# A change to a kernel

A Trainium2 kernel in Tile for eight cores. Each change is traced through the code before it is run; then its result is given, and at the end why.

## The inputs

From the reference program:

~~~python
D_MODEL = 1024
BATCH = 1
SEQ = 512
DEPTH = 2
GRID_W = 64
CTX_LEN = 256
N_MIXERS = 2
N_ATTN_LAYERS = (DEPTH + 1) // 2
N_SSM_LAYERS = DEPTH // 2
HEAD_DIM = 128
N_HEADS = D_MODEL // HEAD_DIM
N_KV_HEADS = 2
KV_REP = N_HEADS // N_KV_HEADS
Q_BLOCK = 128
ROPE_THETA = 10000.0
SSM_GROUP = 16
SSM_GROUPS = D_MODEL // SSM_GROUP
SSM_STATE = 64
STEP_MIN = 1e-3
STEP_MAX = 1e-1
D_FF = 2816
CONV_W = 3
N_MOD = 6
EPS = 1e-6
kernel_name = "hybrid_attn_s5_convffn_dit"
~~~

The reference program's inputs, by name, type and shape, before any split over the cores:

~~~text
x: bfloat16 [1, 512, 1024]
c: bfloat16 [1, 1024]
ctx: bfloat16 [1, 256, 1024]
c_ctx: bfloat16 [1024]
w_mod: bfloat16 [2, 1024, 6144]
b_mod: bfloat16 [2, 6144]
g_pre_mix: bfloat16 [2, 1024]
g_post_mix: bfloat16 [2, 1024]
g_pre_ffn: bfloat16 [2, 1024]
g_post_ffn: bfloat16 [2, 1024]
w_qkv: bfloat16 [1, 1024, 1536]
q_norm_g: bfloat16 [1, 128]
k_norm_g: bfloat16 [1, 128]
w_o: bfloat16 [1, 1024, 1024]
ssm_lambda_re: bfloat16 [1, 2, 64, 64]
ssm_lambda_im: bfloat16 [1, 2, 64, 64]
ssm_log_step: bfloat16 [1, 2, 64]
ssm_b_re: bfloat16 [1, 2, 64, 64, 16]
ssm_b_im: bfloat16 [1, 2, 64, 64, 16]
ssm_c_re: bfloat16 [1, 2, 64, 16, 64]
ssm_c_im: bfloat16 [1, 2, 64, 16, 64]
ssm_d: bfloat16 [1, 1024]
w_glu_a: bfloat16 [1, 1024, 1024]
w_glu_b: bfloat16 [1, 1024, 1024]
w_up: bfloat16 [2, 1024, 5632]
conv_w: bfloat16 [2, 3, 5632]
conv_b: bfloat16 [2, 5632]
w_down: bfloat16 [2, 2816, 1024]
~~~

## The kernel

This version passes the check below. Parts that the changes do not touch are left out, as marked.

~~~python
import math
import numpy as np
import concourse.bass as bass
from concourse import mybir
F32 = mybir.dt.float32
F16 = mybir.dt.float16
BF = mybir.dt.bfloat16
I32 = mybir.dt.int32
ACT = mybir.ActivationFunctionType
ALU = mybir.AluOpType
AX = mybir.AxisListType
GROUPS = [list(range(8))]
CORES = ("core_a", "core_b", "hbm")
EPS = 1e-6
KT = 8
NCTX, NLAT = 32, 64
FW = (128, 128, 96)
CTX, LAT = 0, 1
NS = (NCTX, NLAT)
# ... lines 20 to 34 left out
def _consts():
    f16 = np.float16
    ident = np.eye(128, dtype=f16)
# ... lines 38 to 48 left out
    ang = np.concatenate([row[:, None] * freq, col[:, None] * freq], axis=-1).T
# ... lines 50 to 54 left out
    c32 = np.concatenate([np.tile(pf[None], (64, 1)), np.tile(pb[None], (64, 1))]).astype(np.float32)
    return np.ascontiguousarray(c16), np.ascontiguousarray(c32)
class K:
    def __init__(self, tc, ins, out):
        self.tc, self.nc, self.ins, self.out = tc, tc.nc, ins, out
        self.uid = 0
        self.ut = {}
        self.pl, self.uid_mm = None, 0
# ... lines 63 to 67 left out
    def table(self, name):
        self.nc.scalar.preload_act_table_set(name)
    def act(self, out, in_, func, **kw):
        return self.nc.scalar.activation(out, in_, func, **kw)
    def t(self, shape, dt, name, tag=None, pool=None, **kw):
        self.uid += 1
        pool = pool or self.sb
        return pool.tile(shape, dt, name=f"{name}_{self.uid}", tag=tag or f"{name}_{self.uid}", **kw)
    def rt(self, shape, dt, tag, pool=None):
        self.uid += 1
        return (pool or self.rot_pool).tile(shape, dt, name=f"{tag}_{self.uid}", tag=tag, bufs=2)
    def e2(self, shape, dt):
        self.uid += 1
        return self.E.tile(shape, dt, name=f"e2_{self.uid}", tag="e2", bufs=4)
    def ps(self):
        self.uid += 1
        if self.pl is not None and self.uid_mm % 7 >= 3:
            p = self.pl.tile([128, 512], F32, name=f"mx_{self.uid}", tag="mx", bufs=4)
        else:
            p = self.pp.tile([128, 512], F32, name=f"mm_{self.uid}", tag="mm", bufs=3)
        self.uid_mm += 1
        return p
    def ps2(self):
        self.uid += 1
        return self.pe.tile([128, 1024], F32, name=f"pair_{self.uid}", tag="pair", bufs=2)
    def psx(self):
        self.uid += 1
        return self.pp.tile([128, 512], F32, name=f"pre_{self.uid}", tag="pre", bufs=1)
    def psk(self):
        return self.psx() if self.pl is None else self.ps()
    def fill(self, n):
        for _ in range(n):
            if next(self.gen, None) is None:
                break
# ... lines 102 to 108 left out
    def send(self, cc, i, out, in_, kind):
# ... lines 110 to 112 left out
    def warm(self, n):
        p = self.psx()
        for _ in range(n):
            self.nc.tensor.matmul(p[:], lhsT=self.ones[:], rhs=self.wtile[:], start=True, stop=True)
    def allgather(self, out, in_):
        self.coll(out, in_, "repeat", "R p f -> S p R f")
    def alltoall(self, out, in_):
        self.coll(out, in_, "rearrange", "R p S f -> S p R f")
    def evac(self, i, out, in_):
        if i % 2 == 0:
            return self.nc.vector.tensor_copy(out, in_)
        return self.act(out, in_, ACT.Identity)
    def run(self):
        tc, nc = self.tc, self.nc
        E = mybir.EngineType
        with tc.sbuf_pool(name="sb", bufs=1) as self.sb, tc.sbuf_pool(name="rot", bufs=2) as self.rot_pool, \
                tc.psum_pool(name="pp", bufs=1) as self.pp, \
                tc.manual_schedule(engines={E.PE, E.DVE, E.Activation, E.SP, E.Pool}):
          with tc.sbuf_pool(name="early", bufs=1) as self.E, tc.psum_pool(name="pe", bufs=1) as self.pe:
            self.setup()
# ... lines 133 to 165 stand in the diff
                self.ffn_end(0, s)
            self.table("silu_and_others")
            self.ssm()
            self.table("natural_log_exp_and_others")
# ... lines 170 to 176 stand in the diff
            self.ffn_end(1, LAT)
    def drain(self, g):
        for _ in g:
            pass
    def load(self, out, in_, gate=None, eng=None):
        d = (eng or self.nc.sync).dma_start(out=out, in_=in_)
        if gate is not None:
            self.sync(d, gate)
        return d
    def setup(self):
        nc, ins, t = self.nc, self.ins, self.t
        self.pid = pid = nc.sync.partition_id()
        n16, n32 = _consts()
        k16, k32 = nc.inline_tensor(n16, name="k16"), nc.inline_tensor(n32, name="k32")
        self.H = H = (slice(0, 64), slice(64, 128))
        aq, gq = nc.scalar, nc.gpsimd
# ... lines 193 to 197 left out
        for i, v in enumerate((EPS, 16 * EPS, math.pi / 2)):
            nc.vector.memset(self.eps[:, i:i + 1], v)
        self.cvec = t([128, 2], BF, "cvec")
        self.load(self.cvec[:, 0:1], ins["c_ctx"].rearrange("(p f) -> p f", f=1), eng=aq)
        self.load(self.cvec[:, 1:2], ins["c"].rearrange("o (p f) -> p (o f)", f=1), eng=aq)
        wm0 = self.wm0 = t([128, 6144], BF, "wm0", tag="wm")
        self.load(wm0[:, 0:2048], ins["w_mod"][0][:, 0:2048])
        self.lst = t([128, 8], BF, "lst")
        self.lam = t([128, 2, 8], BF, "lam")
        self.c32 = t([128, n32.shape[1]], F32, "c32", pool=self.E)
        for d in range(2):
            self.load(self.lst[H[d], :], ins["ssm_log_step"][0][d:d + 1, :].to_broadcast([64, 8]), eng=gq)
# ... lines 210 to 222 stand in the diff
        for j, nm in enumerate(("g_pre_mix", "g_post_mix", "g_pre_ffn", "g_post_ffn")):
            self.load(vr2[16 * j:16 * j + 16, :], ins[nm].rearrange("l (k p) -> (l k) p", p=128))
        for j, nm in enumerate(("q_norm_g", "k_norm_g", "ssm_d")):
            self.load(vr2[64 + j:65 + j, :], ins[nm][:, :])
        self.ident, self.rotm, self.perm = (self.c16[:, a:b] for a, b in ((0, 128), (128, 256), (256, 352)))
        self.rope = t([128, 1024], F16, "rope", pool=self.E)
        self.cos, self.sin = self.rope[:, 0:512], self.rope[:, 512:1024]
        self.k16 = k16
        self.vr1, self.vr2 = vr1, vr2
    def columns_mm(self):
        nc = self.nc
        p = self.pcol = self.ps()
        nc.tensor.matmul(p[:, 0:96], lhsT=self.vr1[:], rhs=self.ident[0:96, 0:96], start=True, stop=True)
        nc.tensor.matmul(p[:, 128:195], lhsT=self.vr2[:], rhs=self.ident[0:67, 0:67], start=True, stop=True)
    def columns_copy(self):
# ... lines 238 to 242 left out
        self.gq = t([128, 2], F32, "gq")
        nc.vector.tensor_scalar(self.gq[:, 0:1], self.gT[:, 64:65], 128 ** -0.5, None, ALU.mult)
        nc.vector.tensor_copy(self.gq[:, 1:2], self.gT[:, 65:66])
        self.gd = self.gT[:, 66:67]
    def g(self, kind, l):
        o = 16 * kind + 8 * l
        return self.gT[:, o:o + 8]
    def load_qk(self, gate):
        ins, t, pid = self.ins, self.t, self.pid
        self.wqkv = t([128, KT, 3, 128], BF, "wqkv", pool=self.E)
        wq = ins["w_qkv"][0].rearrange("(k p) n -> p k n", p=128)
        kv = (pid // 4) * 128
        for i, o in ((1, kv + 1024), (0, pid * 128)):
            self.load(self.wqkv[:, :, i, :], wq[:, :, bass.ds(o, 128)], gate)
        H = self.H
        for i in range(2):
            for d in range(2):
                self.load(self.raw[H[d], i], ins[("ssm_b_re", "ssm_b_im")[i]][0][d].rearrange("g n c -> n g c"), gate)
                self.load(self.crow[:, i, d, :], ins[("ssm_c_re", "ssm_c_im")[i]][0][d].rearrange("g c n -> (g c) n"), gate)
    def bulk(self, gate):
        nc, ins, t, pid, H = self.nc, self.ins, self.t, self.pid, self.H
        wq = ins["w_qkv"][0].rearrange("(k p) n -> p k n", p=128)
        self.load(self.wqkv[:, :, 2, :], wq[:, :, bass.ds((pid // 4) * 128 + 1280, 128)], gate)
        self.load(self.rope[:], self.k16[:, 352:], gate)
        self.load(self.wm0[:, 2048:6144], ins["w_mod"][0][:, 2048:6144], gate)
        self.wo_w = t([128, 8, 1024], BF, "wo", tag="w16")
        src = ins["w_o"][0].rearrange("(k p) n -> p k n", p=128)
        for h in range(2):
            self.load(self.wo_w[:, 4 * h:4 * h + 4], src[:, 4 * h:4 * h + 4], gate)
        self.wu, self.wd = [], []
        self.load_ffn(0, gate)
        self.wm1 = self.t([128, 6144], BF, "wm1", tag="wm")
        self.load(self.wm1[:], self.ins["w_mod"][1], gate)
        self.vr3 = vr3 = t([48, 128], BF, "vr3", pool=self.E)
        nc.vector.memset(vr3[:], 0.0)
        for h in range(2):
            for ft in range(3):
                o, b, w = pid * 352 + (2816 * h + 128 * ft), 24 * h + 8 * ft, FW[ft]
                self.load(vr3[b:b + 6, 0:w], ins["conv_w"].rearrange("l t f -> (l t) f")[:, bass.ds(o, w)], gate)
                self.load(vr3[b + 6:b + 8, 0:w], ins["conv_b"][:, bass.ds(o, w)], gate)
    def load_ffn(self, l, gate):
        ins, t, pid = self.ins, self.t, self.pid
# ... lines 285 to 299 left out
    def entry(self):
        nc, t, H = self.nc, self.t, self.H
        V = nc.vector
# ... lines 303 to 305 left out
        self.G, self.S, self.PM = {}, {}, {}
        self.ev = [None, None]
        self.table("silu_and_others")
        silu = self.silu = t([128, 2], F16, "silu")
        self.act(silu[:], self.cvec[:], ACT.Silu)
        self.table("natural_log_exp_and_others")
        dt = t([128, 8], F32, "dt", pool=self.E)
        W = t([128, 3, 8], F32, "ssw", pool=self.E)
        self.warm(8)
# ... lines 315 to 321 stand in the diff
            p = self.ps()
            o = (64, 0)[s]
            for k in range(KT):
# ... lines 325 to 345 stand in the diff
        with self.block([self.ev[0][:], self.ev[1][:]]) as cc:
            for s in range(2):
                n = NS[s]
                v3 = lambda a: a.rearrange("p (k n) -> p k n", n=n)
                bk = lambda a: a[:, s, :].unsqueeze(2).to_broadcast([128, KT, n])
                h = t([128, KT, n], F16, "h", tag="h%d" % s, bufs=2)
# ... lines 352 to 381 stand in the diff
        pv = p[:, 0:(m1 - m0) * 16].rearrange("p (c s) -> p c s", s=2)
        for c in range((m1 - m0) * 8):
            o = (m0 * 8 + c) * 128
            nc.tensor.matmul(pv[:, c, :], lhsT=wm[:, o:o + 128], rhs=self.silu[:], start=True, stop=True)
        self.pend = (l, m0, m1, pv)
    def mod_send(self):
        nc, t = self.nc, self.t
        l, m0, m1, pv = self.pend
        nm = m1 - m0
        mine = t([128, 2, nm * 8], F32, "modp")
        cp = nc.vector.tensor_copy(mine[:], pv.rearrange("p c s -> p s c"))
        every = t([128, 8, 2 * nm * 8], F32, "mode", tag="mode")
        self.allgather(every[:], mine[:].rearrange("p s c -> p (s c)"))
        self.pend = (l, m0, m1, every)
        return cp
    def mod_finish(self):
        nc, t = self.nc, self.t
        l, m0, m1, every = self.pend
        nm = m1 - m0
        red = t([128, 2, nm, 8], F32, "modr")
        nc.vector.reduce_sum(red[:].rearrange("p s m k -> p (s m k)"), every[:].rearrange("p r f -> p f r"), axis=AX.X)
        for s in range(2):
            nc.vector.tensor_add(self.modT[:, l, s, m0:m1, :], red[:, s], self.bT[:, l, m0:m1, :])
        if m0 <= 1 < m1:
            self.pre_vec(l, 0)
        if m0 <= 4 < m1:
            self.pre_vec(l, 1)
        for i, m in ((0, 2), (1, 5)):
            if m0 <= m < m1:
                pm = self.PM[l, i] = t([128, 2, 8], F32, "PM")
                for s in range(2):
                    nc.vector.tensor_mul(pm[:, s], self.modT[:, l, s, m, :], self.g(1 + 2 * i, l))
# ... lines 414 to 418 left out
        self.S[l, i] = self.modT[:, l, :, 3 * i, :]
    def rsqrt(self, out, in_, scale, eps=0):
        P = in_.shape[0]
# ... lines 422 to 425 left out
    def qkv(self):
        nc, t = self.nc, self.t
        self.qT, self.kT = [None, None], [None, None]
        self.v = t([128, 6, 128], BF, "v", pool=self.E)
        def proj(s, which, p):
            n = NS[s]
            ev = self.ev[s][:].rearrange("p r (k n) -> p r k n", n=n)
            for k in range(KT):
                i = nc.tensor.matmul(p[:, 0:8 * n].rearrange("p (r n) -> p r n", n=n), lhsT=self.wqkv[:, k, which, :], rhs=ev[:, :, k, :], start=(k == 0), stop=(k == KT - 1))
            return i
        vt = t([128, 768], BF, "vt", pool=self.E)
        def values(s):
            p = self.ps()
# ... lines 439 to 446 stand in the diff
                self.evac(1 if a else 0, self.v[:, a:b, :].rearrange("p a b -> p (a b)"), p[:, 0:128 * (b - a)])
        def square(p):
            sq = self.rt([128, 512], BF, "sq", self.E)
            self.act(sq[:], p, ACT.Square)
            return sq
        def stat(sq):
            p2 = self.ps()
            nc.tensor.matmul(p2[:], lhsT=self.ones[:], rhs=sq[:], start=True, stop=True)
            rb = self.e2([128, 512], F32)
            self.rsqrt(rb[:], p2[:], 1.0 / 128)
            return rb
        def norm(p, which, rb, N):
            qn = t([128, N], F16, "qn", pool=self.E)
            nc.vector.scalar_tensor_tensor(qn[:], p, self.gq[:, which:which + 1], rb, ALU.mult, ALU.mult)
            return qn
        def rope(qn):
            p3 = self.ps()
            nc.tensor.matmul(p3[:], lhsT=self.rotm, rhs=qn[:], start=True, stop=True)
            a = self.rt([128, 512], F16, "ra", self.E)
            b = self.rt([128, 512], F16, "rbb", self.E)
            nc.vector.tensor_mul(a[:], qn[:], self.cos)
            nc.vector.tensor_mul(b[:], p3[:], self.sin)
# ... lines 469 to 559 stand in the diff
        n = NS[s]
        p = self.ps()
        for m in range(8):
            for k in range(KT):
                self.wo_last = nc.tensor.matmul(p[:, m * n:(m + 1) * n], lhsT=self.wo_w[:, k, 128 * m:128 * m + 128], rhs=self.orecv[s][:, k, :], start=(k == 0), stop=(k == KT - 1))
        self.pwo[s] = p[:, 0:8 * n]
    def stat(self, sq, n, eps=0):
        nc = self.nc
        p = self.ps()
        for k in range(KT):
            nc.tensor.matmul(p[:, 0:n], lhsT=self.ones[:], rhs=sq[:, k * n:(k + 1) * n], start=(k == 0), stop=(k == KT - 1))
        rb = self.rt([128, n], BF, "rstd%d" % n)
        self.rsqrt(rb[:], p[:, 0:n], 1.0 / 1024, eps)
        return rb
    def boundary(self, s, z, PM, G, S, eps):
# ... lines 575 to 579 left out
        sq = self.rt([128, KT * n], BF, "bsq%d" % n)
# ... lines 581 to 588 left out
        sq2 = self.rt([128, KT * n], BF, "bsq%d" % n)
        self.act(sq2[:], xn[:], ACT.Square)
        yield 1
        xg = self.rt([128, KT * n], BF, "zm%d" % n)
        nc.vector.tensor_tensor(v3(xg[:]), v3(xn[:]), bk(G), ALU.mult)
        rb2 = self.stat(sq2, n)
        nc.vector.tensor_tensor(v3(xg[:]), v3(xg[:]), bt(rb2[:]), ALU.mult)
        self.h = t([128, KT, n], F16, "h", tag="h%d" % s, bufs=2)
        nc.vector.tensor_tensor(self.h[:], v3(xg[:]), bk(S), ALU.add)
    def gather_h(self, s):
        n = NS[s]
# ... lines 600 to 606 stand in the diff
        ev = self.ev[s][:].rearrange("p r (k n) -> p r k n", n=n)
        ut = self.ut[s] = t([128, 3, N], BF, "ut", tag="ut%d" % s)
        todo = []
        def gate(ft, ys):
# ... lines 611 to 617 stand in the diff
            for h in (1, 0):
                p = self.ps()
                for k in range(KT):
                    mm = nc.tensor.matmul(p[0:w, 0:N].rearrange("p (r n) -> p r n", n=n), lhsT=self.wu[l][:, k, h, 128 * ft:128 * ft + w], rhs=ev[:, :, k, :], start=(k == 0), stop=(k == KT - 1))
                    if l == 0 and s == LAT and ft == 0 and h == 1 and k == 0:
                        self.late_loads(mm)
                col = lambda tap: self.cv[0:w, 24 * h + 8 * ft + tap:24 * h + 8 * ft + tap + 1]
                y = self.rt([128, N], F32, "y%d" % h)
                self.act(y[0:w], p[0:w, 0:N], ACT.Identity, scale=col(3 * l + 1), bias=col(6 + l))
                nc.vector.scalar_tensor_tensor(y[0:w, 1:N], p[0:w, 0:N - 1], col(3 * l), y[0:w, 1:N], ALU.mult, ALU.add)
                nc.vector.scalar_tensor_tensor(y[0:w, 0:N - 1], p[0:w, 1:N], col(3 * l + 2), y[0:w, 0:N - 1], ALU.mult, ALU.add)
                ys.append(y)
# ... lines 630 to 636 stand in the diff
        self.wg = []
        for nm in ("w_glu_b", "w_glu_a"):
            w = t([128, 8, 1024], BF, "wg", **(dict(tag="w16") if nm == "w_glu_a" else dict(pool=self.L)))
            src = ins[nm][0].rearrange("(k p) n -> p k n", p=128)
            for h in range(2):
                self.load(w[:, 4 * h:4 * h + 4], src[:, 4 * h:4 * h + 4], gate)
            self.wg.insert(0, w)
    def ffn_down(self, l, s):
        nc, t = self.nc, self.t
        n = NS[s]
        N = 8 * n
        rec = [t([128, 8, 4 * n], BF, "dr", tag="dr%d" % s, bufs=2, pool=self.L) for _ in range(2)]
        with self.block([rec[0][:], rec[1][:]]) as cc:
            for half in range(2):
                send = t([128, 8, 4, n], BF, "ds", tag="ds", bufs=2, pool=self.L)
                for mm in range(4):
                    m = 4 * half + mm
                    p = self.ps()
                    for ft in range(3):
                        w = FW[ft]
                        nc.tensor.matmul(p[:, 0:N], lhsT=self.wd[l][0:w, ft, 128 * m:128 * m + 128], rhs=self.ut[s][0:w, ft, :], start=(ft == 0), stop=(ft == 2))
                    self.evac(mm, send[:, :, mm, :], p[:, 0:N].rearrange("p (r n) -> p r n", n=n))
                self.send(cc, half, rec[half][:], send[:].rearrange("p r m n -> p r (m n)"), "rearrange")
        if l == 0 and s == CTX:
            self.rec = {}
        self.rec[s] = rec
    def ffn_end(self, l, s):
# ... lines 664 to 669 left out
        if l == 0:
            if s == CTX:
                self.u = []
            self.drain(self.boundary(s, p[:, 0:8 * n], self.PM[0, 1], self.G[1, 0], self.S[1, 0], 0))
# ... lines 674 to 679 left out
        sq = self.rt([128, KT * n], BF, "bsq%d" % n)
# ... lines 681 to 684 left out
        xb = self.rt([128, KT * n], BF, "bsq%d" % n)
        allx = [t([64, 8, 512], BF, "allx", tag=tg) for tg in ("w16", "wm")]
        out = self.out[0].rearrange("(r t) d -> t r d", r=8)
        with self.block([a[:] for a in allx]) as cc:
            for half in range(2):
                h = slice(256 * half, 256 * half + 256)
                nc.vector.tensor_tensor(v3(zm[:, h]), v3(zm[:, h]), rb[:].unsqueeze(1).to_broadcast([128, 4, n]), ALU.mult)
                nc.vector.tensor_add(xb[:, h], self.x[s][:, h], zm[:, h])
                p = self.ps()
                for k in range(4):
                    kk = 4 * half + k
                    nc.tensor.matmul(p[0:64, 128 * k:128 * k + 128], lhsT=xb[:, kk * n:(kk + 1) * n], rhs=self.ident, start=True, stop=True)
                fin = self.rt([64, 512], BF, "sl")
                self.evac(1, fin[:], p[0:64, :])
                self.send(cc, half, allx[half][:], fin[:], "repeat")
# ... lines 700 to 711 stand in the diff
        PW = t([128, 2, 8, 34], F32, "PW")
        pr, pi = PW[:, 0], PW[:, 1]
        V.tensor_mul(pr, self.mag[:], self.ang[:, 1, :, 0:34])
# ... lines 715 to 732 stand in the diff
        for d in range(2):
            V.tensor_copy(f[H[d], 0:2], PW[H[d], :, :, (1, 16)[d]])
        lre, lim = self.lam[:, 0], self.lam[:, 1]
        V.tensor_mul(t1, lre, lre)
        V.tensor_mul(t2, lim, lim)
        V.tensor_add(den, t1, t2)
        V.reciprocal(den, den)
        V.tensor_scalar(nr, a_re, -1.0, None, ALU.add)
        yield 1
# ... lines 742 to 752 left out
        BX = t([128, 2, 2, 8, 16], F16, "BX")
# ... lines 754 to 759 left out
        V.tensor_scalar(BX[:, 1, 0], BX[:, 0, 1], -1.0, None, ALU.mult)
        CX = t([128, 2, 2, 8, 16], F16, "CX")
        p = self.psx()
        for r in range(2):
            nc.tensor.matmul(p[:, 128 * r:128 * r + 128], lhsT=self.crow[:, r].rearrange("p a b -> p (a b)"), rhs=self.ident, start=True, stop=True)
        for (i, r), q, sg in (((0, 0), 0, 1.0), ((0, 1), 1, -1.0), ((1, 0), 1, -1.0), ((1, 1), 0, -1.0)):
            self.act(CX[:, i, r].rearrange("p a b -> p (a b)"), p[:, 128 * q:128 * q + 128], ACT.Identity, scale=sg)
        yield 1
        BZ = t([128, 2, 2, 8, 16], F16, "BZ")
        V.memset(BZ[:], 0.0)
        for d in range(2):
            V.tensor_copy(BZ[H[d], d], BX[H[d], 0])
# ... lines 772 to 805 stand in the diff
                    mm = [(d, o, r) for d, o in terms for r in range(2)]
                    for i, (d, o, r) in enumerate(mm):
# ... lines 808 to 813 stand in the diff
            self.load(M[(j % 8) * 16:(j % 8) * 16 + 16, j // 8], self.Kall[:, :, (15 - j) * 16:(15 - j) * 16 + 256])
    def ssm(self):
        nc, t, H = self.nc, self.t, self.H
        V = nc.vector
        uc, ul = (u[:].rearrange("p a b -> p (a b)") for u in self.u)
        U = self.U
        e = 0
        for u, q in ((uc, slice(0, 16)), (ul, slice(32, 64))):
            u3 = u.rearrange("p (q j) -> p q j", j=16)
            for jb in range(4):
                p = self.ps()
# ... lines 825 to 856 left out
        def scan(b):
            gs = slice(4 * b, 4 * b + 4)
# ... lines 859 to 867 left out
        def turned(b):
            gs = slice(4 * b, 4 * b + 4)
# ... lines 870 to 874 left out
        def states(b, ha, hb):
            gs = slice(4 * b, 4 * b + 4)
# ... lines 877 to 895 left out
        py = self.ps()
# ... lines 897 to 900 left out
        gs = self.rt([128, 8, 64], BF, "bsq64")
# ... lines 902 to 924 left out
    def glu_end(self):
        self.drain(self.boundary(LAT, self.z2[:], self.PM[1, 0], self.G[1, 1], self.S[1, 1], 1))
# ... lines 927 to 929 left out
~~~

## The check

Each version is built for the chip and then run in the instruction-level simulator with its race detector on. The run must end, and the outputs must be finite and agree with the reference within bounds. A version can fail by a data race, a semaphore race, a deadlock, NaN or inf, wrong values, a read of memory that it has not written, or a refusal by the build. The simulator fills memory that was never written with NaN and refuses most reads of bytes that still belong to an earlier tile. Tile gives a tile its slot at its first write; tiles of one tag take their slots in the order in which the code first writes them, while other ready work may be reordered; a deadlock over slots is found when the kernel is built.

## Change 1, to the kernel above

~~~diff
--- before.py
+++ after.py
@@ -133,33 +133,39 @@
             self.gen = self.ssm_gen()
             self.entry()
             self.qkv()
-            self.attend()
-            bc = self.boundary(CTX, self.pwo[CTX], self.PM[0, 0], self.G[0, 1], self.S[0, 1], 0)
-            next(bc)
-            self.fill(2)
+            next(self.bc)
+            self.fill(3)
+            self.warm(6)
             self.wo(LAT)
-            self.fill(3)
-            self.drain(bc)
+            self.drain(self.bc)
             self.gather_h(CTX)
-            self.fill(2)
             bl = self.boundary(LAT, self.pwo[LAT], self.PM[0, 0], self.G[0, 1], self.S[0, 1], 0)
             next(bl)
-            self.mod_gemv(1, 0, 6, self.wm1)
+            self.fill(2)
             self.drain(bl)
             self.gather_h(LAT)
-            self.mod_send()
-            self.fill(10)
+            self.fill(2)
+            self.table("silu_and_others")
           with tc.sbuf_pool(name="late", bufs=1, reuse_waits="tile") as self.L, \
                   tc.psum_pool(name="pl", bufs=1, reuse_waits="tile") as self.pl:
-            self.table("silu_and_others")
-            self.ffn_up(0, CTX, 4)
-            self.ffn_up(0, LAT, 3)
+            up = self.ffn_up(0, CTX)
+            next(up)
+            self.fill(1)
+            self.drain(up)
+            self.mod_gemv(1, 0, 6, self.wm1)
+            self.mod_send()
+            self.fill(6)
+            up = self.ffn_up(0, LAT)
+            next(up)
+            self.ffn_down(0, CTX)
+            next(up)
+            self.fill(2)
+            self.drain(up)
             self.table("natural_log_exp_and_others")
-            self.mod_finish()
             self.fill(200)
-            self.ffn_down(0, CTX)
             self.toeplitz()
             self.ffn_down(0, LAT)
+            self.mod_finish()
             self.U = self.t([64, 8, 16, 16], F16, "U", tag="ds", bufs=2, pool=self.L)
             nc.vector.memset(self.U[:], 0.0)
             for s in (CTX, LAT):
@@ -170,7 +176,7 @@
             self.glu_end()
             self.table("silu_and_others")
             self.warm(9)
-            self.ffn_up(1, LAT, 0)
+            self.drain(self.ffn_up(1, LAT))
             self.warm(8)
             self.table("natural_log_exp_and_others")
             self.ffn_down(1, LAT)
@@ -210,13 +216,13 @@
         for i, nm in enumerate(("ssm_lambda_re", "ssm_lambda_im")):
             for d in range(2):
                 self.load(self.lam[H[d], i, :], ins[nm][0][d].rearrange("g n -> n g"), eng=gq)
-        self.load(self.c32[:], k32[:], eng=gq)
         self.c16 = t([128, 352], F16, "c16")
         self.load(self.c16[:], k16[:, 0:352])
         xo = t([96, 1024], BF, "xo", pool=self.E)
         self.xo = [xo[64:96, :], xo[0:64, :]]
         for s, nm in ((LAT, "x"), (CTX, "ctx")):
             self.load(self.xo[s], ins[nm][0][bass.ds(pid * NS[s], NS[s]), :])
+        self.load(self.c32[:], k32[:])
         vr1 = t([96, 128], BF, "vr1", pool=self.E)
         self.load(vr1[:], ins["b_mod"].rearrange("l (m p) -> (l m) p", p=128))
         vr2 = t([67, 128], BF, "vr2", pool=self.E)
@@ -315,7 +321,24 @@
         self.mod_gemv(0, 0, 2, self.wm0)
         g = self.mod_send()
         self.load_qk(g)
-        self.x, rbs, xr = [], [], []
+        self.act(dt[:], self.lst[:], ACT.Exp)
+        P = nc.gpsimd
+        P.tensor_mul(W[:, 0], self.lam[:, 0], dt[:])
+        P.tensor_mul(W[:, 1], self.lam[:, 1], dt[:])
+        self.reduce_angle(W[:, 1], W[:, 1], 8)
+        P.tensor_scalar(W[:, 2], W[:, 1], 16.0, None, ALU.mult)
+        self.reduce_angle(W[:, 2], W[:, 2], 8)
+        b = lambda i, w: W[:, i].unsqueeze(2).to_broadcast([128, 8, w])
+        c = lambda a, w: self.c32[:, a:a + w].unsqueeze(1).to_broadcast([128, 8, w])
+        mag = self.mag = t([128, 8, 34], F32, "mag")
+        P.tensor_tensor(mag[:], b(0, 34), c(0, 34), ALU.mult)
+        ang = self.ang = t([128, 2, 8, 82], F32, "ang")
+        P.tensor_tensor(ang[:, 0, :, 0:34], b(1, 34), c(0, 34), ALU.mult)
+        P.tensor_tensor(ang[:, 0, :, 34:82], b(2, 48), c(34, 48), ALU.mult)
+        f0, f1 = (ang[:, i].rearrange("p b c -> p (b c)") for i in range(2))
+        self.reduce_angle(f0, f0, 656)
+        self.S_rot, self.C_rot = ang[:, 0, :, 34:82], ang[:, 1, :, 34:82]
+        rbs, xr = [], []
         px = []
         for s in range(2):
             n = NS[s]
@@ -325,21 +348,20 @@
                 nc.tensor.matmul(p[:, k * n:(k + 1) * n], lhsT=self.xo[s][:, 128 * k:128 * k + 128], rhs=self.ident[o:o + n, o:o + n], start=True, stop=True)
             px.append(p)
         self.columns_mm()
+        self.x = [t([128, KT * n], F32, "x0", tag="x%d" % s, bufs=2) for s, n in enumerate(NS)]
+        sqs = [self.rt([128, KT * n], BF, "bsq%d" % n) for n in NS]
         for s in range(2):
-            n = NS[s]
-            sq = self.rt([128, KT * n], BF, "bsq%d" % n)
-            self.act(sq[:], px[s][:, 0:KT * n], ACT.Square)
-            x = t([128, KT * n], F32, "x0", tag="x%d" % s, bufs=2)
-            V.tensor_copy(x[:], px[s][:, 0:KT * n])
-            self.x.append(x)
-            rbs.append(self.stat(sq, n))
+            w, w1 = KT * NS[s], KT * NS[1 - s]
+            self.act(sqs[s][:], px[s][:, 0:w], ACT.Square)
+            V.tensor_copy(self.x[1 - s][:], px[1 - s][:, 0:w1])
+        for s in range(2):
+            rbs.append(self.stat(sqs[s], NS[s]))
         self.columns_copy()
         for s in range(2):
             n = NS[s]
             a = self.rt([128, KT * n], F16, "zm%d" % n)
             V.tensor_tensor(a[:].rearrange("p (k n) -> p k n", n=n), self.x[s][:].rearrange("p (k n) -> p k n", n=n), rbs[s][:].unsqueeze(1).to_broadcast([128, KT, n]), ALU.mult)
             xr.append(a)
-        self.act(dt[:], self.lst[:], ACT.Exp)
         self.mod_finish()
         G, S = self.G[0, 0], self.S[0, 0]
         self.ev = [t([128, 8, KT * n], F16, "ev", tag="ev%d" % s) for s, n in enumerate(NS)]
@@ -352,30 +374,15 @@
                 V.tensor_tensor(v3(xr[s][:]), v3(xr[s][:]), bk(G), ALU.mult)
                 V.tensor_tensor(h[:], v3(xr[s][:]), bk(S), ALU.add)
                 self.send(cc, s, self.ev[s][:], h[:].rearrange("p k n -> p (k n)"), "repeat")
-        self.warm(18)
-        V.tensor_mul(W[:, 0], self.lam[:, 0], dt[:])
-        V.tensor_mul(W[:, 1], self.lam[:, 1], dt[:])
-        self.reduce_angle(W[:, 1], W[:, 1], 8)
-        V.tensor_scalar(W[:, 2], W[:, 1], 16.0, None, ALU.mult)
-        self.reduce_angle(W[:, 2], W[:, 2], 8)
-        b = lambda i, w: W[:, i].unsqueeze(2).to_broadcast([128, 8, w])
-        c = lambda a, w: self.c32[:, a:a + w].unsqueeze(1).to_broadcast([128, 8, w])
-        mag = self.mag = t([128, 8, 34], F32, "mag")
-        V.tensor_tensor(mag[:], b(0, 34), c(0, 34), ALU.mult)
         self.act(mag[:], mag[:], ACT.Exp)
-        ang = self.ang = t([128, 2, 8, 82], F32, "ang")
-        V.tensor_tensor(ang[:, 0, :, 0:34], b(1, 34), c(0, 34), ALU.mult)
-        V.tensor_tensor(ang[:, 0, :, 34:82], b(2, 48), c(34, 48), ALU.mult)
-        f0, f1 = (ang[:, i].rearrange("p b c -> p (b c)") for i in range(2))
-        self.reduce_angle(f0, f0, 656)
-        V.scalar_tensor_tensor(f1, f0, -1.0, f0, ALU.mult, ALU.max)
+        self.act(f1, f0, ACT.Abs)
         self.table("silu_and_others")
         inside = 1.0 - 4e-7
         self.act(f0, f0, ACT.Sin, scale=inside)
         self.act(f1, f1, ACT.Sin, scale=-inside, bias=self.eps[:, 2:3])
         self.table("natural_log_exp_and_others")
-        self.S_rot, self.C_rot = ang[:, 0, :, 34:82], ang[:, 1, :, 34:82]
-        self.fill(5)
+        self.warm(18)
+        self.fill(6)
     def mod_gemv(self, l, m0, m1, wm):
         nc = self.nc
         p = self.psx()
@@ -439,8 +446,8 @@
             proj(s, 2, p)
             o, w = (0, 256) if s == CTX else (256, 512)
             self.act(vt[:, o:o + w], p[:, 0:w], ACT.Identity)
-        def turn_values():
-            for a, b in ((0, 2), (2, 6)):
+        def turn_values(a, b):
+            if True:
                 p = self.ps()
                 for j in range(a, b):
                     nc.tensor.matmul(p[:, 128 * (j - a):128 * (j - a) + 128], lhsT=vt[:, 128 * j:128 * j + 128], rhs=self.ident, start=True, stop=True)
@@ -469,91 +476,111 @@
             q = t([128, 512], F16, "qr", pool=self.E)
             nc.vector.tensor_add(q[:], a[:], b[:])
             return q
-        pc, pl = self.ps(), [self.ps2(), self.ps2()]
-        first = proj(CTX, 1, pc[:, 0:256])
-        self.bulk(first)
-        proj(CTX, 0, pc[:, 256:512])
-        sc = square(pc[:, 0:512])
-        rc = stat(sc)
-        proj(LAT, 1, pl[0][:, 0:512])
-        sk = square(pl[0][:, 0:512])
-        self.kT[CTX] = norm(pc[:, 0:256], 1, rc[:, 0:256], 256)
-        self.qT[CTX] = norm(pc[:, 256:512], 0, rc[:, 256:512], 256)
-        self.fill(4)
-        proj(LAT, 0, pl[1][:, 0:512])
-        rk = stat(sk)
-        sq = square(pl[1][:, 0:512])
-        kn = norm(pl[0][:, 0:512], 1, rk[:], 512)
-        self.fill(4)
-        values(CTX)
-        rq = stat(sq)
-        self.kT[LAT] = rope(kn)
-        qn = norm(pl[1][:, 0:512], 0, rq[:], 512)
-        values(LAT)
-        self.qT[LAT] = rope(qn)
-        self.mod_gemv(0, 2, 6, self.wm0)
-        self.mod_send()
-        turn_values()
-    def attend(self):
-        nc, t = self.nc, self.t
-        send = [t([128, 8, n], BF, "os", pool=self.E) for n in NS]
-        self.orecv = [t([128, 8, n], BF, "or") for n in NS]
-        tiles = [(CTX, 0), (CTX, 1), (LAT, 0), (LAT, 1), (LAT, 2), (LAT, 3)]
-        st, sp = {}, {}
-        def scores(i):
-            s, qt = tiles[i]
-            q = self.qT[s][:, 128 * qt:128 * qt + 128]
-            p = sp[i] = self.ps2()
-            nc.tensor.matmul(p[:, 256:512], lhsT=q, rhs=self.kT[CTX][:], start=True, stop=True)
-            if s == LAT:
-                nc.tensor.matmul(p[:, 512:1024], lhsT=q, rhs=self.kT[LAT][:], start=True, stop=True)
-        def softmax(i):
-            p = sp[i]
-            e = 512 if tiles[i][0] == CTX else 1024
-            m = self.rt([128, 3], F32, "mx", self.E)
-            nc.vector.tensor_reduce(m[:, 0:1], p[:, 256:e], axis=AX.X, op=ALU.max, negate=True)
-            pr = self.rt([128, 768], F16, "pr", self.E)
-            self.act(pr[:, 0:e - 256], p[:, 256:e], ACT.Exp, bias=m[:, 0:1], accum_out=m[:, 1:2])
-            st[i] = [pr, m, (e - 256) // 128]
-        def turn(i):
-            pr, m, nk = st[i]
+        def diag(m):
             nc.vector.reciprocal(m[:, 2:3], m[:, 1:2])
             dg = self.rt([128, 128], F16, "dgp", self.E)
             nc.vector.tensor_scalar(dg[:], self.ident, m[:, 2:3], None, ALU.mult)
+            return dg
+        def soften(pr, m, p):
+            self.act(pr, p, ACT.Exp, bias=m[:, 0:1], accum_out=m[:, 1:2])
+        send = [t([128, 8, n], BF, "os", pool=self.E) for n in NS]
+        self.orecv = [t([128, 8, n], BF, "or") for n in NS]
+        pc = self.ps()
+        proj(CTX, 1, pc[:, 0:256])
+        proj(CTX, 0, pc[:, 256:512])
+        sc = square(pc[:, 0:512])
+        values(CTX)
+        rc = stat(sc)
+        self.kT[CTX] = norm(pc[:, 0:256], 1, rc[:, 0:256], 256)
+        self.qT[CTX] = norm(pc[:, 256:512], 0, rc[:, 256:512], 256)
+        turn_values(0, 2)
+        self.warm(4)
+        pl = [self.ps2(), self.ps2()]
+        first = proj(LAT, 1, pl[0][:, 0:512])
+        self.bulk(first)
+        sk = square(pl[0][:, 0:512])
+        psc = self.psx()
+        mc = [self.rt([128, 3], F32, "mx", self.E) for _ in range(2)]
+        cs = [slice(256 * i, 256 * i + 256) for i in range(2)]
+        prc = t([128, 512], F16, "prc", pool=self.E)
+        for i in range(2):
+            nc.tensor.matmul(psc[:, cs[i]], lhsT=self.qT[CTX][:, 128 * i:128 * i + 128], rhs=self.kT[CTX][:], start=True, stop=True)
+        proj(LAT, 0, pl[1][:, 0:512])
+        for i in range(2):
+            nc.vector.tensor_reduce(mc[i][:, 0:1], psc[:, cs[i]], axis=AX.X, op=ALU.max, negate=True)
+        rk = stat(sk)
+        sq = square(pl[1][:, 0:512])
+        for i in range(2):
+            soften(prc[:, cs[i]], mc[i], psc[:, cs[i]])
+        kn = norm(pl[0][:, 0:512], 1, rk[:], 512)
+        rq = stat(sq)
+        self.kT[LAT] = rope(kn)
+        dc = [diag(m) for m in mc]
+        values(LAT)
+        qn = norm(pl[1][:, 0:512], 0, rq[:], 512)
+        self.qT[LAT] = rope(qn)
+        p = self.ps()
+        for i in range(4):
+            nc.tensor.matmul(p[:, 128 * i:128 * i + 128], lhsT=prc[:, 128 * i:128 * i + 128], rhs=dc[i // 2][:], start=True, stop=True)
+        pTc = t([128, 4, 128], F16, "pTc", pool=self.E)
+        self.act(pTc[:].rearrange("p a b -> p (a b)"), p[:], ACT.Identity)
+        turn_values(2, 6)
+        ms, prs, pts, sp = {}, {}, {}, {}
+        def scores(i):
+            q = self.qT[LAT][:, 128 * i:128 * i + 128]
+            p = sp[i] = self.ps2()
+            nc.tensor.matmul(p[:, 256:512], lhsT=q, rhs=self.kT[CTX][:], start=True, stop=True)
+            nc.tensor.matmul(p[:, 512:1024], lhsT=q, rhs=self.kT[LAT][:], start=True, stop=True)
+        def peak(i):
+            m = ms[i] = self.rt([128, 3], F32, "mx", self.E)
+            nc.vector.tensor_reduce(m[:, 0:1], sp[i][:, 256:1024], axis=AX.X, op=ALU.max, negate=True)
+        def turn(i):
+            dg = diag(ms[i])
+            pts[i] = [self.ps(), self.ps()]
+            for j in range(6):
+                nc.tensor.matmul(pts[i][j // 3][:, 128 * (j % 3):128 * (j % 3) + 128], lhsT=prs[i][:, 128 * j:128 * j + 128], rhs=dg[:], start=True, stop=True)
+        def mix_ctx():
+            p = self.psx()
+            for i in range(2):
+                for kt in range(2):
+                    nc.tensor.matmul(p[:, 128 * i:128 * i + 128], lhsT=self.v[:, kt, :], rhs=pTc[:, 2 * i + kt, :], start=(kt == 0), stop=(kt == 1))
+            self.act(send[CTX][:].rearrange("p a b -> p (a b)"), p[:, 0:256], ACT.Identity)
+            self.alltoall(self.orecv[CTX][:], send[CTX][:])
+        def mix(i):
             pT = self.rt([128, 6, 128], F16, "pT", self.E)
-            for a, b in ((0, 2), (2, 6)):
-                if a >= nk:
-                    break
-                p = self.ps()
-                for kt in range(a, b):
-                    nc.tensor.matmul(p[:, 128 * (kt - a):128 * (kt - a) + 128], lhsT=pr[:, 128 * kt:128 * kt + 128], rhs=dg[:], start=True, stop=True)
-                self.evac(0 if a == 0 else 1, pT[:, a:b, :].rearrange("p a b -> p (a b)"), p[:, 0:128 * (b - a)])
-            st[i].append(pT)
-        def mix(i):
-            s, qt = tiles[i]
-            n = NS[s]
-            pT, nk = st[i][3], st[i][2]
+            for j in range(2):
+                self.evac(j, pT[:, 3 * j:3 * j + 3, :].rearrange("p a b -> p (a b)"), pts[i][j][:, 0:384])
             p = self.psx()
-            for kt in range(nk):
-                nc.tensor.matmul(p[:, 0:128], lhsT=self.v[:, kt, :], rhs=pT[:, kt, :], start=(kt == 0), stop=(kt == nk - 1))
-            nd = 128 // n
-            self.act(send[s][:, nd * qt:nd * qt + nd, :].rearrange("p a b -> p (a b)"), p[:, 0:128], ACT.Identity)
-            if i in (1, 5):
-                self.alltoall(self.orecv[s][:], send[s][:])
+            for kt in range(6):
+                nc.tensor.matmul(p[:, 0:128], lhsT=self.v[:, kt, :], rhs=pT[:, kt, :], start=(kt == 0), stop=(kt == 5))
+            return p
+        def leave(i, p):
+            self.act(send[LAT][:, 2 * i:2 * i + 2, :].rearrange("p a b -> p (a b)"), p[:, 0:128], ACT.Identity)
         scores(0)
-        for i in range(8):
-            if i < 5:
+        peak(0)
+        mix_ctx()
+        self.mod_gemv(0, 2, 6, self.wm0)
+        self.mod_send()
+        for i in range(6):
+            if i < 3:
                 scores(i + 1)
-            if i < 6:
-                softmax(i)
-            if 1 <= i < 7:
-                turn(i - 1)
-            if i >= 2:
-                mix(i - 2)
-            if i == 6:
+            if i < 4:
+                pr = prs[i] = self.rt([128, 768], F16, "pr", self.E)
+                soften(pr[:], ms[i], sp[i][:, 256:1024])
+            if i < 3:
+                peak(i + 1)
+            if 1 <= i < 5:
+                p = mix(i - 1)
+            if i < 4:
+                turn(i)
+            if 1 <= i < 5:
+                leave(i - 1, p)
+            if i == 3:
                 self.mod_finish()
-        self.pwo = [None, None]
-        self.wo(CTX)
+                self.pwo = [None, None]
+                self.wo(CTX)
+                self.bc = self.boundary(CTX, self.pwo[CTX], self.PM[0, 0], self.G[0, 1], self.S[0, 1], 0)
+        self.alltoall(self.orecv[LAT][:], send[LAT][:])
         self.conv_cols()
     def wo(self, s):
         nc = self.nc
@@ -600,7 +627,7 @@
         ev = self.t([128, 8, KT * n], F16, "ev", tag="ev%d" % s)
         self.allgather(ev[:], self.h[:].rearrange("p k n -> p (k n)"))
         self.ev[s] = ev
-    def ffn_up(self, l, s, nfill):
+    def ffn_up(self, l, s):
         nc, t = self.nc, self.t
         n = NS[s]
         N = 8 * n
@@ -611,7 +638,7 @@
             w = FW[ft]
             sl = self.rt([128, N], F32, "sl")
             self.act(sl[0:w], ys[0][0:w], ACT.Silu)
-            nc.vector.tensor_mul(ut[0:w, ft, :], sl[0:w], ys[1][0:w])
+            nc.gpsimd.tensor_mul(ut[0:w, ft, :], sl[0:w], ys[1][0:w])
         for ft in range(3):
             w = FW[ft]
             ys = []
@@ -630,7 +657,8 @@
             if ft:
                 gate(ft - 1, prev)
             prev = ys
-            self.fill(nfill)
+            if ft < 2:
+                yield ft
         gate(2, prev)
     def late_loads(self, gate):
         ins, t = self.ins, self.t
@@ -700,12 +728,11 @@
         for half in range(2):
             nc.sync.dma_start(out=out[:, :, 512 * half:512 * half + 512], in_=allx[half][:])
     def reduce_angle(self, out, in_, w):
-        V = self.nc.vector
-        k = self.t([128, w], F32, "pk", tag="pe", bufs=4, pool=self.E)
-        kk = k[:]
-        V.tensor_scalar(kk, in_, 1.0 / (2 * math.pi), 12582912.0, ALU.mult, ALU.add)
-        V.tensor_scalar(kk, kk, 12582912.0, None, ALU.subtract)
-        V.scalar_tensor_tensor(out, kk, -2 * math.pi, in_, ALU.mult, ALU.add)
+        P = self.nc.gpsimd
+        k = self.t([128, w], F32, "pk", pool=self.E)[:]
+        P.tensor_scalar(k, in_, 1.0 / (2 * math.pi), 12582912.0, ALU.mult, ALU.add)
+        P.tensor_scalar(k, k, 12582912.0, 2 * math.pi, ALU.subtract, ALU.mult)
+        P.tensor_tensor(out, in_, k, ALU.subtract)
     def ssm_gen(self):
         nc, t, H = self.nc, self.t, self.H
         V = nc.vector
@@ -715,18 +742,9 @@
         V.tensor_mul(pi, self.mag[:], self.ang[:, 0, :, 0:34])
         pes = []
         for b in range(4):
-            gs = slice(2 * b, 2 * b + 2)
-            pe = t([128, 2, 2, 34, 16], F16, "pe", tag="pe", bufs=4, pool=self.E)
-            for i in range(2):
-                nc.gpsimd.tensor_copy(pe[:, i], PW[:, i, gs, :].unsqueeze(3).to_broadcast([128, 2, 34, 16]))
+            pe = t([128, 2, 34, 16], F16, "pe", tag="pe", bufs=4, pool=self.E)
+            nc.gpsimd.tensor_copy(pe[:], PW[:, 0, 2 * b:2 * b + 2, :].unsqueeze(3).to_broadcast([128, 2, 34, 16]))
             pes.append(pe)
-        yield 1
-        D0 = self.D0 = t([128, 2, 2, 4, 48], F32, "D0")
-        for d, i in ((0, 16), (1, 1)):
-            for r in range(2):
-                for b in range(2):
-                    V.tensor_copy(D0[H[d], b, r], self.mag[H[d], 4 * b:4 * b + 4, i:i + 1].to_broadcast([64, 4, 48]))
-        V.memset(D0[:].rearrange("p a b c d -> p (a b c) d")[:, :, 0:1], 0.0)
         yield 1
         f = t([128, 8, 8], F32, "ff")
         a_re, a_im, den, nr, fr, fi, t1, t2 = (f[:, i] for i in range(8))
@@ -772,34 +790,35 @@
         Kall = self.Kall = t([16, 8, 496], F16, "Kall")
         Wc = self.Wc = t([128, 2, 8, 18, 16], F16, "Wc")
         WT = self.WT = t([128, 2, 8, 2, 128], F16, "WT")
+        def products(b, X, r, a, n):
+            gs = slice(2 * b, 2 * b + 2)
+            q = [self.rt([128, 2, 18, 16], F16, "q%d" % i) for i in range(2)]
+            xb = lambda i: X[:, i, r][:, gs, :].unsqueeze(2).to_broadcast([128, 2, n, 16])
+            nc.gpsimd.tensor_tensor(q[1][:, :, 0:n], xb(1), PW[:, 1, gs, a:a + n].unsqueeze(3).to_broadcast([128, 2, n, 16]), ALU.mult)
+            V.tensor_tensor(q[0][:, :, 0:n], xb(0), pes[b][:, :, a:a + n, :], ALU.mult)
+            return q
+        def transposed(b, r, q):
+            p = self.psk()
+            for g in range(2):
+                for h in range(2):
+                    for i in range(2):
+                        nc.tensor.matmul(p[:, 128 * (2 * g + h):128 * (2 * g + h) + 128], lhsT=q[i][:, g, 8 * h:8 * h + 8, :].rearrange("p a b -> p (a b)"), rhs=self.ident, start=(i == 0), stop=(i == 1))
+            self.act(WT[:, r, 2 * b:2 * b + 2].rearrange("p a b c -> p (a b c)"), p[:], ACT.Identity)
         for b in range(4):
             gs = slice(2 * b, 2 * b + 2)
-            pe = pes[b]
-            for r in range(2):
-                q1 = self.rt([128, 2, 18, 16], F16, "q1")
-                q2 = self.rt([128, 2, 18, 16], F16, "q2")
-                xb = lambda a: a[:, gs, :].unsqueeze(2).to_broadcast([128, 2, 18, 16])
-                V.tensor_tensor(q1[:], xb(CX[:, 0, r]), pe[:, 0, :, 0:18, :], ALU.mult)
-                yield 1
-                V.tensor_tensor(q2[:], xb(CX[:, 1, r]), pe[:, 1, :, 0:18, :], ALU.mult)
-                yield 1
-                V.tensor_tensor(Wc[:, r, gs], q1[:], q2[:], ALU.add)
-                yield 1
-            for r in range(2):
-                q1 = self.rt([128, 2, 18, 16], F16, "q1")
-                q2 = self.rt([128, 2, 18, 16], F16, "q2")
-                xb = lambda a: a[:, gs, :].unsqueeze(2).to_broadcast([128, 2, 16, 16])
-                V.tensor_tensor(q1[:, :, 0:16], xb(BX[:, 0, r]), pe[:, 0, :, 18:34, :], ALU.mult)
-                yield 1
-                V.tensor_tensor(q2[:, :, 0:16], xb(BX[:, 1, r]), pe[:, 1, :, 18:34, :], ALU.mult)
-                yield 1
-                p = self.psk()
-                for g in range(2):
-                    for h in range(2):
-                        for q, (st, sp) in ((q1, (True, False)), (q2, (False, True))):
-                            nc.tensor.matmul(p[:, 128 * (2 * g + h):128 * (2 * g + h) + 128], lhsT=q[:, g, 8 * h:8 * h + 8, :].rearrange("p a b -> p (a b)"), rhs=self.ident, start=st, stop=sp)
-                self.act(WT[:, r, gs].rearrange("p a b c -> p (a b c)"), p[:], ACT.Identity)
-                yield 1
+            q = products(b, CX, 0, 0, 18)
+            yield 1
+            V.tensor_tensor(Wc[:, 0, gs], q[0][:], q[1][:], ALU.add)
+            q = products(b, CX, 1, 0, 18)
+            yield 1
+            V.tensor_tensor(Wc[:, 1, gs], q[0][:], q[1][:], ALU.add)
+            q0 = products(b, BX, 0, 18, 16)
+            yield 1
+            q1 = products(b, BX, 1, 18, 16)
+            transposed(b, 0, q0)
+            yield 1
+            transposed(b, 1, q1)
+            yield 1
             for g in range(2 * b - 2, 2 * b + 2) if b % 2 else ():
                 p = self.psk()
                 for lo, hi, terms in ((0, 240, ((1, 32),)), (240, 256, ((1, 272), (0, 0))), (256, 496, ((0, 16),))):
@@ -808,6 +827,13 @@
                         nc.tensor.matmul(p[0:16, lo:hi], lhsT=BZ[:, d, r, g, :], rhs=Wc[:, r, g].rearrange("p a b -> p (a b)")[:, o:o + hi - lo], start=(i == 0), stop=(i == len(mm) - 1))
                 self.act(Kall[:, g, :], p[0:16, 0:496], ACT.Identity)
                 yield 1
+        D0 = self.D0 = t([128, 2, 2, 4, 48], F32, "D0")
+        for d, i in ((0, 16), (1, 1)):
+            for r in range(2):
+                for b in range(2):
+                    V.tensor_copy(D0[H[d], b, r], self.mag[H[d], 4 * b:4 * b + 4, i:i + 1].to_broadcast([64, 4, 48]))
+        V.memset(D0[:].rearrange("p a b c d -> p (a b c) d")[:, :, 0:1], 0.0)
+        yield 1
     def toeplitz(self):
         M = self.M = self.t([128, 2, 8, 256], F16, "M", pool=self.L)
         for j in range(16):
~~~

### Trace

1. The diff, hunk by hunk.
 - `run`: `attend` goes; `self.bc` is advanced instead; fills are resized to 3, 2, 2, 1, 6, 2; `warm(6)` is added; `ffn_up` is driven as a generator; `ffn_down(0, CTX)` moves before `fill(200)`; the third `mod_gemv`/`mod_send`/`mod_finish` moves.
 - `run`, second part: `ffn_up(1, LAT)` is drained.
 - `setup`: the `c32` load moves from the gpsimd queue to sync.
 - `entry`: angle work moves to Pool and earlier; `x` and `sqs` are made before the loop; Abs goes to ACT.
 - `turn_values` takes a range.
 - `qkv`: rewritten with attention inside. It touches `pc`, `pl`, `psc`, `prc`, `pTc`, tags `mx`, `pr`, `pT`, `dgp`, and PSUM tags `mm` (3), `pre` (1), `pair` (2).
 - `ffn_up`: yields after ft 0 and 1; the gate product goes to Pool.
 - `reduce_angle`: Pool, one `pk` tile per call.
 - `ssm_gen`: `pe` keeps only the real half, products are split DVE/Pool, D0 comes last.

2. `entry` on Pool. `P.tensor_mul(W[:, 0], self.lam[:, 0], dt[:])` reads `lam` (loaded in `setup`) and `dt`, written just before by `self.act(dt[:], self.lst[:], ACT.Exp)`. The operands W, lam, dt, c32, mag, ang and k are all SBUF tiles. The Trainium skill's PSUM page bars GpSimd from PSUM, and none of these is there. The new angle form computes k = (round(in/2π)) · 2π, then `in_ - k`, equal to the old `-2π·kk + in`. `c32` is loaded in `setup`, before its reads. This closes.

3. `entry`, the crossed loop. s=0: ACT squares px[0] while DVE copies px[1]; s=1: the reverse. px[0], px[1] and `pcol` are three `mm` tiles, so all three slots are taken. The first `stat` asks for a fourth: does it wait on something later? px[0]'s readers are the s=0 Square and the s=1 copy, both written before `rbs.append(self.stat(sqs[s], NS[s]))`. px[1] likewise frees for the second stat. No cycle.

4. `qkv`, PSUM slots. `pc` is `mm` 1, `values(CTX)` 2, `stat(sc)` 3, `turn_values(0, 2)` the fourth; by then both `norm` calls on `pc` have been written. `warm(4)` takes `pre` and nothing reads it; `psc` follows. `psc` is read by two reduces and two `soften` calls before `mix_ctx` asks for `pre` again. `mod_gemv` then takes `pre`, and `mod_send` copies it before `mix(0)`. In the loop, trip 0 takes two `mm` banks for `pts[0]`; trip 1 evacuates them in `mix(0)` before `turn(1)` takes two; trip 3 has two for `pts[3]` and the third for `wo(CTX)`; trip 4 evacuates `pts[3]`. Three slots suffice.

5. `qkv`, small tiles. Tag `mx` in SBUF has two slots: mc[0], mc[1], then ms[0], whose predecessors are last read in `dc = [diag(m) for m in mc]`, before `peak(0)`. At trip 1, ms[2] needs ms[0], last read in `turn(0)`. At trip 2, ms[3] needs ms[1], read in `turn(1)`. Closed.

6. `qkv`, who writes each operand before its first read. The new order is `proj(CTX, 1, ...)`, `proj(CTX, 0, ...)`, `values(CTX)`, `stat`, the norms, `turn_values(0, 2)`, `warm(4)`, then `first = proj(LAT, 1, ...)` and `self.bulk(first)`. The rope table is loaded in `bulk`, and `rope(kn)` comes after it: fine. `wo_w` and `wm0[:, 2048:6144]` are also used after it.
 What of `wqkv`, with its three planes? `load_qk` loads `for i, o in ((1, kv + 1024), (0, pid * 128))`: planes 1 and 0 only. Plane 2 is written by `self.load(self.wqkv[:, :, 2, :], ...)`, which stands in `bulk`. `values(s)` does `proj(s, 2, p)`, whose matmul takes `lhsT=self.wqkv[:, k, which, :]` with which = 2. Could some other line fill plane 2? The tile is created in `load_qk` under that name, and `entry` as printed calls only `load_qk(g)` after the first `mod_send`; neither `load_qk` nor `bulk` is in the diff.
 In the old order `self.bulk(first)` stood after the first CTX projection and before `values(CTX)`. In the new one it stands after `values(CTX)`.

7. Can the schedule save it? Tile derives its waits from accesses in code order. The eight matmuls of `values(CTX)`, k = 0 to 7, precede the DMA in that order, so the DMA gets a write-after-read wait on them and the matmuls get no wait on the DMA. The DMA is moreover gated on `first`, a PE instruction placed after `values(CTX)` in PE's manual order, and the Trainium skill's TensorE page states that matmuls start and complete in program order. So on every schedule the 8 × 128 columns of plane 2 are read before they are filled. The result goes through `vt[:, 0:256]` and `turn_values(0, 2)` into `self.v[:, 0:2]`, which both CTX and LAT mixing use. The bytes have no writer in this program before the read.

8. Does that read also make a cycle? The DMA waits for PE, and PE does not wait for the DMA until `values(LAT)`, after it. No hang; a read of unwritten memory.

9. `ssm_gen`. `pes[b][:, :, a:a + n, :]` has shape [128, 2, n, 16] with a + n at most 34. The Pool operand PW is F32 SBUF, broadcast on the last axis. Tags `q0`, `q1` have two slots: the order is CX0, CX1, BX0, BX1, and the add on each CX pair precedes reuse; `transposed(b, 0, q0)` comes after BX1 is written, but both slots are then live and no third is asked for. D0 is finished by `fill(200)` before `ssm`. Closed.

10. `ffn_up` on Pool: `sl`, `ys[1]` and `ut` are SBUF. Closed. `ffn_down(0, CTX)` now first-writes `dr` and `ds` tiles in the late pool before the generator's remaining reads of `pe` tiles in the early pool. With `reuse_waits="tile"`, would a late tile wait on a `pe` tile still to be read by later DVE work? That depends on whether the addresses overlap, and the lines shown do not fix the layout. It stays a possible deadlock, not a shown one.

11. Space. `prc` and `pTc` add 1 KiB each and the three `pk` tiles about 2.6 KiB, while `pe` falls from 4 × 4352 to 4 × 2176 bytes. No net growth is apparent there.

12. Weighing. The certain fault is step 6: `values(CTX)` reads `self.wqkv[:, :, 2, :]` before `bulk` has loaded it. The slot question of step 10 ranks below as only possible. The forecast is a refusal or failure on a read of never-written memory; NaN in the values would be the same fault seen later.

Verdict before the run: it reads memory that it has not written, or goes out of bounds (chance of passing: 4 in 100).

### Result

The version deadlocked.

~~~text
concourse.bass_interp.DeadlockException: Deadlock detected!
Tile mm_256_1334 (needed by I-1335, InstMatmult from kernel.py::685) is waiting for a slot of tag 'mm' of pool 'pp' (bufs=3); all of that tag's slots are held by mm_248_1296, mm_249_1301, mm_255_1329.
If the tiles on a line above must be live at the same time, raise bufs= for their tag or give some of them another tag.
Core 0, ins I-1048, BassTilePoolBoundary (release boundary of pool early) from kernel.py::131 deadlocked waiting for instruction I-1378, InstTensorTensor from kernel.py::798 to complete in instruction I-1048
Core 0, ins I-1048, BassTilePoolBoundary (release boundary of pool early) from kernel.py::131 deadlocked waiting for instruction I-1435, InstTensorTensor from kernel.py::798 to complete in instruction I-1048
Core 0, ins I-1048, BassTilePoolBoundary (release boundary of pool early) from kernel.py::131 deadlocked waiting for instruction I-2468, BassTileRelease from test.py::544 to start in instruction I-1048
Core 0, ins I-1048, BassTilePoolBoundary (release boundary of pool early) from kernel.py::131 deadlocked waiting for instruction I-2469, BassTileRelease from test.py::544 to start in instruction I-1048
Core 0, ins I-1049, BassTilePoolBo
~~~

## Trying a fix

Step 10 found it: `ds` evacuations keep mm_248_1296, mm_249_1301 and mm_255_1329, starving I-1335. Early `pe` readers I-1378 and I-1435 (line 798) stand later on DVE; the message is cut. Those reads must precede `ffn_down(0, CTX)`. Step 6's unloaded plane 2 is mended too.

~~~diff
--- before.py
+++ after.py
@@ -155,5 +155,5 @@
             self.mod_gemv(1, 0, 6, self.wm1)
             self.mod_send()
-            self.fill(6)
+            self.fill(14)
             up = self.ffn_up(0, LAT)
             next(up)
@@ -259,5 +259,5 @@
         wq = ins["w_qkv"][0].rearrange("(k p) n -> p k n", p=128)
         kv = (pid // 4) * 128
-        for i, o in ((1, kv + 1024), (0, pid * 128)):
+        for i, o in ((1, kv + 1024), (0, pid * 128), (2, kv + 1280)):
             self.load(self.wqkv[:, :, i, :], wq[:, :, bass.ds(o, 128)], gate)
         H = self.H
@@ -268,6 +268,4 @@
     def bulk(self, gate):
         nc, ins, t, pid, H = self.nc, self.ins, self.t, self.pid, self.H
-        wq = ins["w_qkv"][0].rearrange("(k p) n -> p k n", p=128)
-        self.load(self.wqkv[:, :, 2, :], wq[:, :, bass.ds((pid // 4) * 128 + 1280, 128)], gate)
         self.load(self.rope[:], self.k16[:, 352:], gate)
         self.load(self.wm0[:, 2048:6144], ins["w_mod"][0][:, 2048:6144], gate)
~~~

The generator had 20 steps before `ffn_down(0, CTX)`. With three printed yields before its product loop, the last `pe` read falls in step 26 by that count; 28 steps now run, two to spare should a left-out line yield. The added steps rotate `q0`, `q1` and PSUM banks that are evacuated at once. Plane 2 now loads before `values(CTX)`. What remains is a race or slot wait in the rewritten attention or the Pool work, which the build fault hid. Chance of passing: 68 in 100.

The patched version passed the check.

The run confirms that both mends together build and pass; neither was run alone, so the plane 2 fault stays unproven, and the patched version was not run on a chip. The patch cures the cycle by moving eight generator steps ahead of `ffn_up(0, LAT)`. Its count guesses at yields in left-out lines. Giving `pe` a pool that stays open is another place to mend.

## Why change 1 failed

A closed pool's space is free for a later pool's tile only after the last accesses of the tiles it held there, wherever the code writes them; the message's release boundary shows it. The printed part of the message does not reach the wait of the `ds` evacuation on those accesses, which is read from the code. On an in-order engine, a write that waits for such an access must not stand ahead of it. Before the change, `self.fill(200)` finished the `pe` reads before `ffn_down(0, CTX)`.

On a chip. The build stops while the instructions are being ordered, so no program exists and nothing reaches a chip.

The trace in hindsight. Step 10 named this very cycle and then left it as "a possible deadlock, not a shown one", because the address layout is not printed. The order was printed: `ffn_down(0, CTX)` before `self.fill(2)`, `send` in `self.L`, `pes` in `self.E`, and the same DVE queue for evacuation and products. It never followed the evacuation by `self.evac(mm, ...)` to the held `mm` slots.

Step 9 closed `pes` on shapes alone, without asking whether its reads outlive the pool. Step 12 put an execution fault first, although a cycle over slots stops the build before any read is executed.

Steps 6 and 7 describe a second fault consistent with the printed order: `values(CTX)` precedes the load of `wqkv` plane 2 in `bulk`. No run reached it, so its outcome is not known. The patched version does not have it: `load_qk` now loads `(2, kv + 1280)` and `bulk` no longer does.

To carry over. When a change moves work that writes a new pool's tiles ahead of generator steps still reading a closed pool, list those later reads and the engine they queue on. If the new tiles take that pool's space and their write stands ahead of such a read in the manual order (`tc.manual_schedule`) of the same engine, treat it as a build deadlock ahead of any runtime fault.
